# A change to a kernel

A Trainium2 kernel in Tile for eight cores. Each change is traced through the code before it is run; then its result is given, and at the end why.

## The reference

~~~python
import math
import jax
import jax.numpy as jnp
from jax import lax
import numpy as np
D_MODEL = 1024
BATCH = 1
SEQ = 512
DEPTH = 2
MEM_LEN = 256
GRID_W = 64
CHUNK = 128
Q_BLOCK = 128
EPS = 1e-6
GM_GROUPS = 4
GM_GROUP_DIM = 128
GM_WIDTH = GM_GROUPS * GM_GROUP_DIM
HEAD_DIM = 64
N_Q_HEADS = 8
N_KV_HEADS = 2
Q_PER_KV = N_Q_HEADS // N_KV_HEADS
ATT_WIDTH = N_Q_HEADS * HEAD_DIM
KV_WIDTH = N_KV_HEADS * HEAD_DIM
ROPE_THETA = 10000.0
MIX_WIDTH = GM_WIDTH + ATT_WIDTH
IN_WIDTH = 2 * GM_WIDTH + ATT_WIDTH + 2 * KV_WIDTH
SPLITS = (GM_WIDTH, 2 * GM_WIDTH, 2 * GM_WIDTH + ATT_WIDTH, 2 * GM_WIDTH + ATT_WIDTH + KV_WIDTH)
X_HEADS = 4
X_HEAD_DIM = D_MODEL // X_HEADS
N_EXPERTS = 16
EC_FACTOR = 2
EXPERT_FF = 1024
kernel_name = 'hybrid_gmlp_gqa_ec_encoder'
def rms_norm(x, g):
    xf = x.astype(jnp.float32)
    y = xf * lax.rsqrt(jnp.mean(xf * xf, axis=-1, keepdims=True) + EPS)
    return (y * g.astype(jnp.float32)).astype(x.dtype)
def axial_rope_tables(seq_len):
    rows = seq_len // GRID_W
    row_id = jnp.repeat(jnp.arange(rows, dtype=jnp.float32), GRID_W)
    col_id = jnp.tile(jnp.arange(GRID_W, dtype=jnp.float32), rows)
    n_pairs = HEAD_DIM // 4
    freqs = jnp.exp(-math.log(ROPE_THETA) * jnp.arange(n_pairs, dtype=jnp.float32) / n_pairs)
    ang = jnp.concatenate([row_id[:, None] * freqs[None, :], col_id[:, None] * freqs[None, :]], axis=-1)
    return jnp.cos(ang), jnp.sin(ang)
def apply_rope(x, cos, sin):
    b, s, h, d = x.shape
    xf = x.astype(jnp.float32).reshape(b, s, h, d // 2, 2)
    x0, x1 = xf[..., 0], xf[..., 1]
    c = cos[None, :, None, :]
    sn = sin[None, :, None, :]
    out = jnp.stack([x0 * c - x1 * sn, x0 * sn + x1 * c], axis=-1)
    return out.reshape(b, s, h, d).astype(x.dtype)
def gmlp_group(u, v, v_norm_g, w_s, b_s):
    b, s, _ = u.shape
    v = rms_norm(v, v_norm_g).reshape(b, s // CHUNK, CHUNK, GM_GROUPS, GM_GROUP_DIM)
    mixed = jnp.einsum('gij,bnjgc->bnigc', w_s, v) + b_s.T[None, None, :, :, None]
    return u * mixed.reshape(b, s, GM_WIDTH)
def gqa_group(q, k, v, q_norm_g, k_norm_g, cos, sin):
    b, s, _ = q.shape
    q = q.reshape(b, s, N_Q_HEADS, HEAD_DIM)
    k = k.reshape(b, s, N_KV_HEADS, HEAD_DIM)
    v = v.reshape(b, s, N_KV_HEADS, HEAD_DIM)
    q = apply_rope(rms_norm(q, q_norm_g), cos, sin) * (HEAD_DIM ** -0.5)
    k = apply_rope(rms_norm(k, k_norm_g), cos, sin)
    n_blk = s // Q_BLOCK
    q_blocks = q.reshape(b, n_blk, Q_BLOCK, N_KV_HEADS, Q_PER_KV, HEAD_DIM).transpose(1, 0, 3, 4, 2, 5)
    def attend(qb):
        sc = jnp.einsum('bkgqd,bskd->bkgqs', qb, k, preferred_element_type=jnp.float32)
        p = jax.nn.softmax(sc, axis=-1).astype(v.dtype)
        return jnp.einsum('bkgqs,bskd->bkgqd', p, v)
    o = lax.map(attend, q_blocks)
    return o.transpose(1, 0, 4, 2, 3, 5).reshape(b, s, ATT_WIDTH)
def memory_cross_attention(h, mem_n, w_q, w_kv, w_o):
    b, s, _ = h.shape
    m = mem_n.shape[1]
    q = (h @ w_q).reshape(b, s, X_HEADS, X_HEAD_DIM) * (X_HEAD_DIM ** -0.5)
    kv = (mem_n @ w_kv).reshape(b, m, 2, X_HEADS, X_HEAD_DIM)
    k, v = kv[:, :, 0], kv[:, :, 1]
    sc = jnp.einsum('bshd,bmhd->bhsm', q, k, preferred_element_type=jnp.float32)
    p = jax.nn.softmax(sc, axis=-1).astype(v.dtype)
    o = jnp.einsum('bhsm,bmhd->bshd', p, v).reshape(b, s, D_MODEL)
    return o @ w_o
def expert_choice_moe(h, w_router, w_gate, w_up, w_down):
    b, s, _ = h.shape
    cap = EC_FACTOR * s // N_EXPERTS
    logits = jnp.einsum('bsd,de->bse', h, w_router, preferred_element_type=jnp.float32)
    aff = jax.nn.softmax(logits, axis=-1)
    gates, idx = lax.top_k(aff.transpose(0, 2, 1), cap)
    b_ix = jnp.arange(b)[:, None, None]
    xs = h[b_ix, idx]
    a = jnp.einsum('becd,edf->becf', xs, w_gate)
    u = jnp.einsum('becd,edf->becf', xs, w_up)
    y = jnp.einsum('becf,efd->becd', jax.nn.silu(a) * u, w_down)
    y = y * gates[..., None].astype(y.dtype)
    return jnp.zeros_like(h).at[b_ix, idx].add(y)
def setup_float32(seed: int = 0) -> dict:
    key = jax.random.key(0)
    ks = jax.random.split(key, 24)
    def nrm(k, shape, scale):
        return jax.random.normal(k, shape, jnp.float32) * scale
    def gain(k, shape):
        return 1.0 + 0.05 * jax.random.normal(k, shape, jnp.float32)
    L, D = DEPTH, D_MODEL
    return {
        'x': nrm(ks[0], (BATCH, SEQ, D), 1.0),
        'mem': nrm(ks[1], (BATCH, MEM_LEN, D), 1.0),
        'mix_norm_g': gain(ks[2], (L, D)),
        'w_in': nrm(ks[3], (L, D, IN_WIDTH), D ** -0.5),
        'gm_v_norm_g': gain(ks[4], (L, GM_WIDTH)),
        'gm_w_s': nrm(ks[5], (L, GM_GROUPS, CHUNK, CHUNK), CHUNK ** -0.5),
        'gm_b_s': gain(ks[6], (L, GM_GROUPS, CHUNK)),
        'q_norm_g': gain(ks[7], (L, HEAD_DIM)),
        'k_norm_g': gain(ks[8], (L, HEAD_DIM)),
        'branch_norm_g': gain(ks[9], (L, 2, GM_WIDTH)),
        'w_out': nrm(ks[10], (L, MIX_WIDTH, D), MIX_WIDTH ** -0.5),
        'xattn_norm_g': gain(ks[11], (L, D)),
        'mem_norm_g': gain(ks[12], (D,)),
        'xattn_w_q': nrm(ks[13], (L, D, D), D ** -0.5),
        'xattn_w_kv': nrm(ks[14], (L, D, 2 * D), D ** -0.5),
        'xattn_w_o': nrm(ks[15], (L, D, D), D ** -0.5),
        'ffn_norm_g': gain(ks[16], (L, D)),
        'w_router': nrm(ks[17], (L, D, N_EXPERTS), D ** -0.5),
        'w_gate': nrm(ks[18], (L, N_EXPERTS, D, EXPERT_FF), D ** -0.5),
        'w_up': nrm(ks[19], (L, N_EXPERTS, D, EXPERT_FF), D ** -0.5),
        'w_down': nrm(ks[20], (L, N_EXPERTS, EXPERT_FF, D), EXPERT_FF ** -0.5),
        'final_norm_g': gain(ks[21], (D,)),
    }
def reference_float32(x, mem, mix_norm_g, w_in, gm_v_norm_g, gm_w_s, gm_b_s, q_norm_g, k_norm_g,
              branch_norm_g, w_out, xattn_norm_g, mem_norm_g, xattn_w_q, xattn_w_kv, xattn_w_o,
              ffn_norm_g, w_router, w_gate, w_up, w_down, final_norm_g):
    cos, sin = axial_rope_tables(x.shape[1])
    mem_n = rms_norm(mem, mem_norm_g)
    for l in range(DEPTH):
        h = rms_norm(x, mix_norm_g[l])
        proj = h @ w_in[l]
        u, v, q, k, vv = jnp.split(proj, SPLITS, axis=-1)
        gm = gmlp_group(jax.nn.gelu(u), jax.nn.gelu(v), gm_v_norm_g[l], gm_w_s[l], gm_b_s[l])
        at = gqa_group(q, k, vv, q_norm_g[l], k_norm_g[l], cos, sin)
        merged = jnp.concatenate([rms_norm(gm, branch_norm_g[l, 0]), rms_norm(at, branch_norm_g[l, 1])], axis=-1)
        x = x + merged @ w_out[l]
        x = x + memory_cross_attention(rms_norm(x, xattn_norm_g[l]), mem_n,
                                       xattn_w_q[l], xattn_w_kv[l], xattn_w_o[l])
        x = x + expert_choice_moe(rms_norm(x, ffn_norm_g[l]), w_router[l], w_gate[l], w_up[l], w_down[l])
    return rms_norm(x, final_norm_g)
_drawn_inputs = setup_float32
def setup_float32(seed=0):
    import zlib
    import numpy as np
    out = dict(_drawn_inputs(seed))
    spreads = {}
    factors = {'xattn_norm_g': 5.971, 'mem_norm_g': 5.861, 'ffn_norm_g': 2.703}
    for name, (base, spread) in spreads.items():
        noise = np.random.default_rng([zlib.crc32(name.encode()), seed]).standard_normal(out[name].shape)
        drawn = base * np.exp(spread * noise) if base else spread * noise
        out[name] = jnp.asarray(drawn.astype(out[name].dtype))
    for name, factor in factors.items():
        out[name] = (out[name] * factor).astype(out[name].dtype)
    return out
def setup_inputs():
    return {k: jnp.asarray(v).astype(jnp.bfloat16) for k, v in setup_float32(0).items()}
def reference(**inputs):
    out = reference_float32(**{k: v.astype(jnp.float32) for k, v in inputs.items()})
    return jax.tree.map(lambda v: v.astype(jnp.bfloat16), out)
~~~

## The kernel

This version passes the check below. Parts that the changes do not touch are left out, as marked.

~~~python
import math
import numpy as np
import concourse.bass as bass
import concourse.tile as tile
from concourse import mybir
D = mybir.dt
F32, F16, BF, F32R = D.float32, D.float16, D.bfloat16, D.float32r
I32 = D.int32
A = mybir.ActivationFunctionType
O = mybir.AluOpType
AX = mybir.AxisListType
G = [list(range(8))]
EPS = 1e-6
P = 128
# ... lines 15 to 25 left out
def _tables():
# ... lines 27 to 31 left out
    C = np.repeat(cs, 2, axis=1).T
    S = np.repeat(sn, 2, axis=1).T.copy()
# ... lines 34 to 44 left out
def kernel(tc, ins, outs):
# ... lines 46 to 49 left out
    V, S, T, Q = nc.vector, nc.scalar, nc.tensor, nc.sync
    st = {"set": None, "pre": None, "since": []}
    def nosync(frm, to):
        tc.add_manual_dep(frm.ins, to.ins.name, mybir.DependencyInfo(mybir.DependencyClass.NoSync, mybir.DependencyReason.DATA), reason="act table order")
# ... lines 54 to 61 left out
        st.update(set=name, pre=p, since=[])
    def act(out, in_, func, **kw):
        need = {A.Ln: EXP_SET, A.Exp: EXP_SET, A.Gelu_apprx_tanh: "gelu_apprx_tanh_and_others", A.Silu: "silu_and_others"}.get(func)
        if need:
            use_set(need)
        i = S.activation(out, in_, func, **kw)
        if need:
            nosync(i, st["pre"])
            st["since"].append(i)
        return i
    def mm(out, lhsT, rhs, start, stop, skip=False, **kw):
        return T.matmul(out, lhsT, rhs, start=start, stop=stop, skip_group_check=skip, **kw)
# ... lines 74 to 79 left out
    ):
        pid = nc.partition_id()
        def ps(shape, dtype=F32):
            return pp.tile(shape, dtype, tag="ps", name="ps")
# ... lines 84 to 90 stand in the diff
        rope_src = rope_d[:, :].rearrange("p (a t) -> p a t", a=2)
        gls = [cp.tile([64, 128], BF, name=f"gl{i}") for i in range(3)]
        rows, nrow = {}, [0, 0, 0]
        def gload(name, i, n, eng, parts):
# ... lines 95 to 102 left out
        S.dma_start(out=cst[:], in_=cst_d[:, :])
        for nm, key in (("qn", "q_norm_g"), ("kn", "k_norm_g")):
            src = ins[key][:, :].unsqueeze(1).broadcast_to([2, 2, 64])
            gload(nm, 1, 2, S, [(0, 2, 0, 128, src, ("l (s p) -> l s p", {"s": 2}))])
        gp = nc.gpsimd
        gp.dma_start(out=rope[:], in_=rope_src[:, :, bass.ds(pid * 64, 64)])
# ... lines 109 to 124 left out
        W, todo = {}, []
        def grab(src, n=1024):
# ... lines 127 to 132 left out
        def load_out(l):
            t = wp.tile([P, 8, 1024], BF, tag="w", name="w", bufs=NB)
            src = ins["w_out"][l]
# ... lines 136 to 143 left out
            t = wp.tile([P, 8, 256], BF, tag="wkv", name="wkv", bufs=2)
# ... lines 145 to 164 left out
        mem_in = xp.tile([P, 2, 1024], BF, tag="x2", name="mem_in")
# ... lines 166 to 170 left out
        gp.dma_start(out=ws[:], in_=ins["gm_w_s"][:, :, :, :].rearrange("l g i j -> i (l g) j"))
        bs = cp.tile([P, 8, 64], BF, name="bs")
        gp.dma_start(out=bs[:], in_=ins["gm_b_s"][:, :, :].rearrange("l g i -> (l g i)").unsqueeze(0).broadcast_to([P, 512]))
        wr = cp.tile([P, 16, 16], BF, name="wr")
        gp.dma_start(out=wr[:], in_=ins["w_router"][:, :, :].rearrange("l (k p) e -> p (l k) e", p=128))
        more(2)
        id32, blk32 = cst[:, 0:128], cst[:, 256:384]
        i2, upper, iota = cst[:, 384:448], cst[:, 448:512], cst[:, 512:513]
        def const(dtype, src, m, a, name, n=P):
            t = cp.tile([P, n], dtype, name=name)
            V.tensor_scalar(t[:], src[:, 0:n], m, a, op0=O.mult, op1=O.add)
# ... lines 182 to 187 stand in the diff
        xT = cp.tile([P, 8, 64], F32, name="xT")
        xps = ps([P, 8, 64], BF)
        for c in range(8):
            T.transpose(xps[:, c, :], x_in[:, c * 128 : c * 128 + 128], idbf[0:64, 0:64])
        V.tensor_copy(xT[:], xps[:])
        gT = [cp.tile([P, 64], F32, name=f"gT{i}") for i in range(3)]
        def gains(i):
            n = nrow[i]
            gps = ps([P, 64], BF)
# ... lines 197 to 210 stand in the diff
            V.tensor_copy(r["upi"][:], upper)
# ... lines 212 to 218 stand in the diff
            for i in range(8):
                T.transpose(wps[:, i, :], ws[:, i, :], idbf[0:64, 0:64])
            r["wst"] = cp.tile([P, 8, 64], BF, name="wst")
            V.tensor_copy(r["wst"][:], wps[:])
            return r
# ... lines 224 to 226 left out
        def exchange(stream, *parts):
            outs_ = [p[0] for p in parts]
            with tc.collective(replica_groups=G, shared_outs=outs_, sems=len(parts), stream=stream) as cc:
                incs = [cc.remote_dma_broadcast_einops(dst, src, remote_sem=s_, **kw) for s_, (dst, src, kw) in zip(cc.sems, parts)]
                for s_, inc, dst in zip(cc.sems, incs, outs_):
                    cc.wait_inc(s_, inc, acquire=[dst])
        def rstd_of(pst, n, tag):
            ln = wk([P, n], F32, tag + "ln")
            act(ln[:], pst, A.Ln, bias=eps[:])
            rs = wk([P, n], F32, tag)
# ... lines 237 to 243 stand in the diff
                mm(pst[:], ones[:], sq[:, c, :], c == 0, c == nch - 1)
            return pst
        def bc(ap, n):
            return ap.unsqueeze(1).broadcast_to([ap.shape[0], n, ap.shape[-1]])
        def gb(g, n=64):
            return g.unsqueeze(2).broadcast_to([g.shape[0], g.shape[1], n])
        def scaled(src, g, nch, ns, tag):
            if ns == 1:
                h = wk([P, nch, 64], F16, tag + "h")
                for a in range(0, nch, 4):
                    V.tensor_tensor(h[:, a : a + 4, :], src[:, a : a + 4, :], gb(g[:, a : a + 4]), op=O.mult)
                return [h]
            xg = wk([P, nch, 64], F32, "xg")
            hi = wk([P, nch, 64], F16, tag + "h")
            lo = wk([P, nch, 64], F16, tag + "l")
            for a in range(0, nch, 4):
                z = slice(a, a + 4)
                V.tensor_tensor(xg[:, z, :], src[:, z, :], gb(g[:, z]), op=O.mult)
                V.tensor_copy(hi[:, z, :], xg[:, z, :])
            for a in range(0, nch, 4):
                z = slice(a, a + 4)
                V.tensor_tensor(lo[:, z, :], xg[:, z, :], hi[:, z, :], op=O.subtract)
            return [hi, lo]
        def split2(src, shape, tag):
            hi, lo = wk(shape, F16, tag), wk(shape, F16, tag + "l")
# ... lines 269 to 271 left out
        def proj(out, lhs, hs, nk=8):
            n = nk * len(hs)
            i = 0
            for h in hs:
                for k in range(nk):
                    mm(out, lhs(k), h[:, k, :], i == 0, i == n - 1)
                    i += 1
        def proj_bank(out, nm, lhs, hs, ks, off=0):
            n = len(hs) * nm * len(ks)
            i = 0
            for h in hs:
                for m in range(nm):
                    for k in ks:
# ... lines 285 to 293 stand in the diff
                    for c in range(2):
                        fc = b * 4 + f
                        T.transpose(pt[:, f, c, :], mem_in[:, c, fc * 128 : fc * 128 + 128], idbf[:])
# ... lines 297 to 313 stand in the diff
            nh = 2 if l == 0 else 1
            pk = ps([P, 256])
            n = 8 * nh
            for i in range(n):
# ... lines 318 to 327 stand in the diff
                ks = [wk([P, 256], F16, "ks")]
                V.tensor_tensor(ks[0][:], pk[:], mrs[:], op=O.mult)
            vs = wk([P, 2, 128], F16, "vs")
            for c in range(2):
                S.activation(vs[:, c, :], pv[:, c, :], A.Copy, scale=mcol[:, c : c + 1])
            exchange("mem", *[(km[l][i][:], ks[i][:], {"repeat": "R p f -> S p R f"}) for i in range(2 - l)], (vm[l][:], vs[:], {"repeat": "R p c f -> S p R c f"}))
        def layer(l, mid):
# ... lines 335 to 342 stand in the diff
            def qk_norm(pq, n, g, tag):
                sq = wk([P, n, 64], F32R, tag + "sq")
                S.activation(sq[:], pq, A.Square)
                pms = ps([P, n, 64])
                mm(pms[:], b64r[:], sq[:], True, True)
                qg = wk([P, n, 64], F32, tag + "g")
                V.tensor_scalar(qg[:], pq, g, None, op0=O.mult)
                ms = wk([P, n, 64], F32, tag + "ms")
# ... lines 351 to 354 left out
                act(ms[:], ms[:], A.Exp, scale=-0.5)
                t1 = wk([P, n, 64], F32, tag + "t1")
                V.tensor_tensor(t1[:], qg[:], bc(rope[:, 0, :], n), op=O.mult)
                t2 = wk([P, n, 64], F32, tag + "t2")
# ... lines 359 to 368 stand in the diff
            kvs = wk([P, ns, 64], F16, "kvs")
            vva = xp.tile([P, 512], AT, tag="vva", name="vva")
            kva = [xp.tile([P, 512], F16, tag=f"kva{i}", name="kva") for i in range(ns)]
            if ns == 1:
                V.tensor_tensor(kvs[:], t1[:], ms[:], op=O.mult)
            else:
                V.tensor_tensor(t1[:], t1[:], ms[:], op=O.mult)
                V.tensor_copy(kvs[:, 0:1, :], t1[:])
# ... lines 377 to 423 stand in the diff
            for i in range(2):
                for kv in range(2):
                    h0 = kv * 64
# ... lines 427 to 431 left out
            for jp in range(2):
                for kv in range(2):
                    h0 = kv * 64
                    sT = ps([P, 2, 256])
                    for jj in range(2):
                        j = jp * 2 + jj
                        for n, (ki, qi) in enumerate(((0, 0), (0, 1), (1, 0))[: 2 * ns - 1]):
                            mm(sT[:, jj, :], ka[ki][h0 : h0 + 64, j * 128 : j * 128 + 128], qf[qi][h0 : h0 + 64, :, :], jj == 0 and n == 0, False, True)
                    for jj in range(2):
# ... lines 441 to 469 stand in the diff
            for g in range(4):
                T.transpose(pv2[:, g, :], vp[:, g, :, :], idA)
            vs = [wk([P, 4, 128], F16, f"vtk{i}") for i in range(ns)]
# ... lines 473 to 476 left out
            for g in range(4):
                for i, v in enumerate(vs):
                    mm(pmx[:, g, :], v[:, g, :], C["wst"][:, l * 4 + g, :], i == 0, i == ns - 1)
            gm = wk([P, 4, 64], F32, "gm")
# ... lines 481 to 494 stand in the diff
                V.tensor_tensor(q2[0][:], pq2[:], bc(rs[:], 8), op=O.mult)
            else:
# ... lines 497 to 503 stand in the diff
                    for o in range(2):
                        h = pr * 2 + o
                        mm(psx[o * 64 : o * 64 + 64, pr, :], q2[0][:, 2 * h + hf, :], km[l][0][:, 2 * h + hf, :], hf == 0, hf == 1)
# ... lines 507 to 513 left out
            for kc in range(2):
                for h in range(4):
                    for hf in range(2):
                        for ki, qi in ((0, 0), (0, 1), (1, 0))[: 2 * ns - 1]:
                            mm(psT[:, kc, h * 64 : h * 64 + 64], km[l][ki][:, 2 * h + hf, kc * 128 : kc * 128 + 128], q2[qi][:, 2 * h + hf, :], first, False, True)
                            first = False
# ... lines 520 to 526 stand in the diff
                mm(psm[:], C["one16"][:], px[:, kc, :], kc == 0, kc == 1)
            po2 = ps([P, 4, 2, 64])
            for h in range(4):
                for dh in range(2):
                    for kc in range(2):
                        mm(po2[:, h, dh, :], vm[l][:, 2 * h + dh, kc, :], px[:, kc, h * 64 : h * 64 + 64], kc == 0, kc == 1)
# ... lines 533 to 586 stand in the diff
            par = ps([P, 512])
            mm(par[:], blk32, da[:].rearrange("p r t -> p (r t)"), True, True)
            ar = wk([P, 512], F32, "qt1")
# ... lines 590 to 594 left out
            prk = ps([P, 512])
            mm(prk[:], C["blkb"][:], C["ccon"][:], True, False, True)
            gd = wk([P, 512], BF, "gd")
            V.tensor_tensor(gd[:], ar[:], thr[:].rearrange("p r t -> p (r t)"), op=O.is_lt)
            mm(prk[:], C["blkb"][:], gd[:], False, False, True)
            for n in range(7):
                R = 7 - n
# ... lines 602 to 604 left out
                R = n
                gu_ = wk([P, 512], BF, "gs", bufs=2)
                c1 = 64 * R + 64
# ... lines 608 to 682 stand in the diff
~~~

## The check

Each version is built for the chip and then run in the instruction-level simulator with its race detector on. The run must end, and the outputs must be finite and agree with the reference within bounds. A version can fail by a data race, a semaphore race, a deadlock, NaN or inf, wrong values, a read of memory that it has not written, or a refusal by the build. The simulator fills memory that was never written with NaN and refuses most reads of bytes that still belong to an earlier tile. Tile gives a tile its slot at its first write; tiles of one tag take their slots in the order in which the code first writes them, while other ready work may be reordered; a deadlock over slots is found when the kernel is built.

## Change 1, to the kernel above

~~~diff
--- before.py
+++ after.py
@@ -84,7 +84,7 @@
         def wk(shape, dtype, tag, bufs=1):
             return kp.tile(shape, dtype, tag=tag, name=tag, bufs=bufs)
         use_set(EXP_SET)
-        x_in = wk([64, 1024], BF, "vt")
+        x_in = wk([64, 1024], BF, "vo0")
         Q.dma_start(out=x_in[:], in_=ins["x"][0, :, :])
         cst = cp.tile([P, 513], F32, name="cst")
         rope = cp.tile([P, 2, 64], F32, name="rope")
@@ -182,6 +182,7 @@
             return t
         idbf = const(BF, id32, 1.0, 0.0, "idbf")
         o1024 = const(F32R, id32, 0.0, 1.0 / 1024, "o1024")
+        o512 = const(F32R, id32, 0.0, 1.0 / 512, "o512")
         b64r = const(F32R, blk32, 1.0 / 64, 0.0, "b64r")
         eps = cp.tile([P, 1], F32, name="eps")
         V.memset(eps[:], EPS)
@@ -197,14 +198,12 @@
             T.transpose(gps[:, 0:n], gls[i][0:n, :], idbf[0:n, 0:n])
             V.tensor_copy(gT[i][:, 0:n], gps[:, 0:n])
         gains(0)
-        gains(1)
         def gain(name, l, n):
             i, a = rows[name]
             return gT[i][:, a + l * n : a + l * n + n]
         def consts2():
             r = {}
             r["id16"] = const(F16, id32, 1.0, 0.0, "id16")
-            r["one32"] = const(F32, id32, 0.0, 1.0, "one32", n=64)
             r["blkb"] = const(BF, blk32, 1.0, 0.0, "blkb")
             r["halfb"] = const(BF, blk32, 0.5, 0.0, "halfb")
             r["upi"] = cp.tile([P, 64], I32, name="upi")
@@ -212,7 +211,9 @@
             r["ccon"] = cp.tile([P, 512], BF, name="ccon")
             for c in range(8):
                 V.memset(r["ccon"][:, c * 64 : c * 64 + 64], c * 0.5)
-            r["o512"] = const(F32R, id32, 0.0, 1.0 / 512, "o512")
+            r["b1024"] = const(BF, id32, 0.0, 1.0 / 1024, "b1024")
+            r["b512"] = const(BF, id32, 0.0, 1.0 / 512, "b512")
+            r["one128"] = const(F32, id32, 0.0, 1.0, "one128")
             r["negb"] = const(BF, id32, 0.0, -1.0, "negb")
             r["one16"] = const(F16, id32, 0.0, 1.0, "one16")
             wps = ps([P, 8, 64], BF)
@@ -237,7 +238,7 @@
             act(rs[:], ln[:], A.Exp, scale=-0.5)
             return rs
         def col_stats(src, nch, ones):
-            sq = wk([P, nch, 64], F32R, "sq", bufs=2)
+            sq = wk([P, nch, 64], ones.dtype, "sq")
             S.activation(sq[:], src, A.Square)
             pst = ps([P, 64])
             for c in range(nch):
@@ -285,9 +286,13 @@
                         mm(out[:, m, :], lhs(m, k), h[:, k - off, :], i == 0, i == n - 1, True)
                         i += 1
         def memory_norm():
+            ss = wk([P, 2], F32, "mss")
+            for c in range(2):
+                junk = wk([P, 1024], F16, "sq")
+                S.activation(junk[:], mem_in[:, c, :], A.Square, scale=1.0 / 32, accum_out=ss[:, c : c + 1])
+            mcol = rstd_of(ss[:], 2, "mcol")
             mh = xp.tile([P, 2, 8, 256], F16, tag="x3", name="mh")
             g = gain("mem", 0, 8)
-            pst = ps([P, 256])
             for b in range(2):
                 pt = ps([P, 4, 2, 128], BF)
                 for f in range(4):
@@ -297,17 +302,18 @@
                 ptv = pt[:].rearrange("p f c n -> p f (c n)")
                 for f in range(4):
                     fc = b * 4 + f
-                    sq = wk([P, 256], F32R, "gs", bufs=2)
-                    S.activation(sq[:], ptv[:, f, :], A.Square)
-                    mm(pst[:], o1024[:], sq[:], fc == 0, fc == 7)
                     S.activation(mh[:, 0, fc, :], ptv[:, f, :], A.Copy, scale=g[:, fc : fc + 1])
                     V.scalar_tensor_tensor(mh[:, 1, fc, :], ptv[:, f, :], g[:, fc : fc + 1], mh[:, 0, fc, :], op0=O.mult, op1=O.subtract)
-            mrs = rstd_of(pst[:], 256, "mrs")
-            pT = ps([P, 2, 128])
+            dm = wk([P, 2, 128], F32, "rz")
             for c in range(2):
-                T.transpose(pT[:, c, :], mrs[:, c * 128 : c * 128 + 128], id32)
-            mcol = wk([P, 2], F32, "mcol")
-            V.tensor_copy(mcol[:], pT[:, :, 0])
+                V.tensor_scalar(dm[:, c, :], id32, mcol[:, c : c + 1], None, op0=O.mult)
+            return mh, dm, mcol
+        def memory_row(mem):
+            mh, dm, mcol = mem
+            pb = ps([P, 256])
+            mm(pb[:], C["one128"][:], dm[:].rearrange("p c t -> p (c t)"), True, True)
+            mrs = cp.tile([P, 256], F32, name="mrs")
+            S.copy(mrs[:], pb[:])
             return mh, mrs, mcol
         def memory_kv(l, wkv, mem):
             mh, mrs, mcol = mem
@@ -318,10 +324,10 @@
                 mm(pk[:], wkv[:, i % 8, 0:128], mh[:, i // 8, i % 8, :], i == 0, i == n - 1)
             pv = ps([P, 2, 128])
             for c in range(2):
-                for i in range(n):
-                    mm(pv[:, c, :], mh[:, i // 8, i % 8, c * 128 : c * 128 + 128], wkv[:, i % 8, 128:256], i == 0, i == n - 1)
+                for i in range(8):
+                    mm(pv[:, c, :], mh[:, 0, i, c * 128 : c * 128 + 128], wkv[:, i, 128:256], i == 0, i == 7)
             if l == 0:
-                k32 = wk([P, 256], F32, "rz")
+                k32 = wk([P, 256], F32, "gd")
                 V.tensor_tensor(k32[:], pk[:], mrs[:], op=O.mult)
                 ks = split2(k32[:], [P, 256], "ks")
             else:
@@ -335,8 +341,16 @@
             ns = 2 if l == 0 else 1
             AT = F32 if l == 0 else F16
             wA, wB = W["qkv", l], W["uv", l]
-            pst = col_stats(xT[:], 8, o1024)
+            on1024, on512 = (o1024, o512) if l == 0 else (C["b1024"], C["b512"])
             hs = scaled(xT, gain("mix", l, 8), 8, ns, "h")
+            if l == 0:
+                pst = col_stats(xT[:], 8, on1024)
+            pk = ps([P, 1, 64])
+            pvv = ps([P, 64])
+            if l == 1:
+                proj(pk[:, 0, :], lambda k: wA[:, k, 512:640], hs)
+                proj(pvv[:], lambda k: wA[:, k, 640:768], hs)
+                pst = col_stats(xT[:], 8, on1024)
             rs = rstd_of(pst[:], 64, "rsx")
             e1 = wk([P, 64], F32, "e1")
             V.tensor_scalar(e1[:], pst[:], EPS, EPS * EPS, op0=O.mult, op1=O.add)
@@ -359,10 +373,10 @@
                 V.tensor_tensor(t2[:], psw[:], bc(rope[:, 1, :], n), op=O.mult)
                 V.tensor_tensor(t1[:], t1[:], t2[:], op=O.add)
                 return t1, ms
-            pk = ps([P, 1, 64])
-            proj(pk[:, 0, :], lambda k: wA[:, k, 512:640], hs)
-            pvv = ps([P, 64])
-            proj(pvv[:], lambda k: wA[:, k, 640:768], hs)
+            if l == 0:
+                proj(pk[:, 0, :], lambda k: wA[:, k, 512:640], hs)
+                proj(pvv[:], lambda k: wA[:, k, 640:768], hs)
+                gains(1)
             t1, ms = qk_norm(pk[:], 1, gain("kn", l, 1), "k")
             vvs = wk([P, 64], AT, "vvs")
             V.tensor_tensor(vvs[:], pvv[:], rs[:], op=O.mult)
@@ -377,47 +391,61 @@
                 V.tensor_tensor(kvs[:, 1:2, :], t1[:], kvs[:, 0:1, :], op=O.subtract)
             gat = {"repeat": "R p f -> S p (R f)"}
             exchange("kv", (vva[:], vvs[:], gat), *[(kva[i][:], kvs[:, i, :], gat) for i in range(ns)])
-            pq = ps([P, 4, 64])
-            for i in range(8 * ns):
-                for c in range(4):
-                    for s in range(2):
-                        k, a = i % 8, s * 256 + c * 64
-                        mm(pq[s * 64 : s * 64 + 64, c, :], wA[:, k, a : a + 64], hs[i // 8][:, k, :], i == 0 and c == 0, i == 8 * ns - 1 and c == 3, True)
-            t1, ms = qk_norm(pq[:], 4, gain("qn", l, 1), "q")
-            qf = [wk([P, 4, 64], F16, f"qf{i}") for i in range(ns)]
-            if ns == 1:
-                V.tensor_tensor(qf[0][:], t1[:], ms[:], op=O.mult)
+            qf = []
+            def do_q():
+                pq = ps([P, 4, 64])
+                for i in range(8 * ns):
+                    for c in range(4):
+                        for s in range(2):
+                            k, a = i % 8, s * 256 + c * 64
+                            mm(pq[s * 64 : s * 64 + 64, c, :], wA[:, k, a : a + 64], hs[i // 8][:, k, :], i == 0 and c == 0, i == 8 * ns - 1 and c == 3, True)
+                t1, ms = qk_norm(pq[:], 4, gain("qn", l, 1), "q")
+                qf.extend(wk([P, 4, 64], F16, f"qf{i}") for i in range(ns))
+                if ns == 1:
+                    V.tensor_tensor(qf[0][:], t1[:], ms[:], op=O.mult)
+                else:
+                    V.tensor_tensor(t1[:], t1[:], ms[:], op=O.mult)
+                    V.tensor_copy(qf[0][:], t1[:])
+                    V.tensor_tensor(qf[1][:], t1[:], qf[0][:], op=O.subtract)
+            def do_uv():
+                pgv = ps([P, 4, 64])
+                proj_bank(pgv, 4, lambda m, k: wB[:, k, 512 + m * 128 : 640 + m * 128], hs, range(8))
+                pgu = ps([P, 4, 64])
+                proj_bank(pgu, 4, lambda m, k: wB[:, k, m * 128 : m * 128 + 128], hs, range(8))
+                gv = wk([P, 4, 64], F32, "gv")
+                V.tensor_tensor(gv[:], pgv[:], bc(rs[:], 4), op=O.mult)
+                gu = wk([P, 4, 64], F32, "gu")
+                V.tensor_tensor(gu[:], pgu[:], bc(rs[:], 4), op=O.mult)
+                act(gv[:], gv[:], A.Gelu_apprx_tanh)
+                act(gu[:], gu[:], A.Gelu_apprx_tanh)
+                if l == 0:
+                    C.update(consts2())
+                    gains(2)
+                pgs = col_stats(gv[:], 4, on512)
+                rv = rstd_of(pgs[:], 64, "rsv")
+                vn = wk([P, 4, 64], AT, "vn")
+                V.tensor_tensor(vn[:], gv[:], bc(rv[:], 4), op=O.mult)
+                va = xp.tile([P, 8, 256], AT, tag="x1", name="va")
+                exchange("va", (va[:], vn[:].rearrange("p g t -> p (g t)"), {"repeat": "R p f -> S p R f"}))
+                return va, gu
+            if l == 0:
+                do_q()
+                va, gu = do_uv()
             else:
-                V.tensor_tensor(t1[:], t1[:], ms[:], op=O.mult)
-                V.tensor_copy(qf[0][:], t1[:])
-                V.tensor_tensor(qf[1][:], t1[:], qf[0][:], op=O.subtract)
-            pgv = ps([P, 4, 64])
-            proj_bank(pgv, 4, lambda m, k: wB[:, k, 512 + m * 128 : 640 + m * 128], hs, range(8))
-            pgu = ps([P, 4, 64])
-            proj_bank(pgu, 4, lambda m, k: wB[:, k, m * 128 : m * 128 + 128], hs, range(8))
-            gv = wk([P, 4, 64], F32, "gv")
-            V.tensor_tensor(gv[:], pgv[:], bc(rs[:], 4), op=O.mult)
-            gu = wk([P, 4, 64], F32, "gu")
-            V.tensor_tensor(gu[:], pgu[:], bc(rs[:], 4), op=O.mult)
-            act(gv[:], gv[:], A.Gelu_apprx_tanh)
-            act(gu[:], gu[:], A.Gelu_apprx_tanh)
-            if l == 0:
-                C.update(consts2())
-                gains(2)
-            pgs = col_stats(gv[:], 4, C["o512"])
-            rv = rstd_of(pgs[:], 64, "rsv")
-            vn = wk([P, 4, 64], AT, "vn")
-            V.tensor_tensor(vn[:], gv[:], bc(rv[:], 4), op=O.mult)
-            va = xp.tile([P, 8, 256], AT, tag="x1", name="va")
-            exchange("va", (va[:], vn[:].rearrange("p g t -> p (g t)"), {"repeat": "R p f -> S p R f"}))
+                va, gu = do_uv()
+                do_q()
             more(2)
+            mid(0)
             ka = kva
             idA = id32 if l == 0 else C["id16"][:]
             pvt = ps([P, 4, 128], AT)
             for j in range(4):
                 T.transpose(pvt[:, j, :], vva[:, j * 128 : j * 128 + 128], idA)
-            vt = wk([P, 4, 128], AT, "vt")
-            V.tensor_copy(vt[:], pvt[:])
+            vo = [wk([P, 4, 128], AT, f"vo{kv}") for kv in range(2)]
+            for kv in range(2):
+                a, b = kv * 64, 64 - kv * 64
+                V.tensor_scalar(vo[kv][:, :, b : b + 64], bc(id32[:, 0:64], 4), 0.0, 1.0, op0=O.mult, op1=O.add)
+                V.tensor_copy(vo[kv][:, :, a : a + 64], pvt[:, :, a : a + 64])
             mx = wk([P, 4], BF, "mx")
             dg = wk([P, 4, 128], BF, "dg")
             pt = [wk([P, 4, 256], AT, f"pt{kv}") for kv in range(2)]
@@ -441,29 +469,7 @@
                         for i in range(2):
                             mm(sT[:, jj, i * 128 : i * 128 + 128], C["negb"][:], dg[:, kv * 2 + i, :], False, jj == 1 and i == 1, True)
                     act(pt[kv][:, jp * 2 : jp * 2 + 2, :], sT[:], A.Exp, scale=0.125)
-            po = ps([P, 256])
-            pz = ps([P, 256])
-            on = C["one32"][:] if l == 0 else C["one16"][:, 0:64]
-            for dst, lw in ((pz, lambda j, h: on), (po, lambda j, h: vt[:, j, h : h + 64])):
-                for j in range(4):
-                    for kv in range(2):
-                        h0 = kv * 64
-                        mm(dst[h0 : h0 + 64, :], lw(j, h0), pt[kv][:, j, :], j == 0, j == 3)
-            rz = wk([P, 256], F32, "rz")
-            act(rz[:], pz[:], A.Ln)
-            act(rz[:], rz[:], A.Exp, scale=-1.0)
-            at = wk([P, 4, 64], F32, "at")
-            V.tensor_tensor(at[:].rearrange("p c t -> p (c t)"), po[:], rz[:], op=O.mult)
-            def branch(src, g, k0, tag):
-                pb = col_stats(src[:], 4, C["o512"])
-                hb = scaled(src, g, 4, ns, "mg" + tag)
-                rb = rstd_of(pb[:], 64, "rb" + tag)
-                pw = ps([P, 8, 64])
-                proj_bank(pw, 8, lambda m, k: W["out", l][:, k, m * 128 : m * 128 + 128], hb, range(k0, k0 + 4), off=k0)
-                u = wk([P, 8, 64], F32, "xg")
-                V.tensor_tensor(u[:], pw[:], bc(rb[:], 8), op=O.mult)
-                V.tensor_tensor(xT[:], xT[:], u[:], op=O.add)
-            mid(0)
+            mid(1)
             vp = wk([P, 4, 2, 64], AT, "vp")
             V.tensor_copy(vp[:].rearrange("p g r t -> p r g t"), va[:, bass.ds((pid // 2) * 2, 2), :].rearrange("p r (g t) -> p r g t", g=4))
             pv2 = ps([P, 4, 128], AT)
@@ -481,14 +487,39 @@
             V.tensor_tensor(gm[:], pmx[:], gb(gain("gv", l, 4)), op=O.mult)
             V.tensor_tensor(gm[:], gm[:], bs[:, l * 4 : l * 4 + 4, :], op=O.add)
             V.tensor_tensor(gm[:], gm[:], gu[:], op=O.mult)
+            po = [ps([P, 256]) for _ in range(2)]
+            for kv in range(2):
+                for j in range(4):
+                    mm(po[kv][:], vo[kv][:, j, :], pt[kv][:, j, :], j == 0, j == 3)
+            rz = wk([P, 256], F32, "rz")
+            for kv in range(2):
+                a, b = kv * 64, 64 - kv * 64
+                act(rz[a : a + 64, :], po[kv][b : b + 64, :], A.Ln)
+            act(rz[:], rz[:], A.Exp, scale=-1.0)
+            at = wk([P, 4, 64], F32, "at")
+            for kv in range(2):
+                a = kv * 64
+                V.tensor_tensor(at[a : a + 64].rearrange("p c t -> p (c t)"), po[kv][a : a + 64, :], rz[a : a + 64, :], op=O.mult)
+            def branch(src, g, k0, tag):
+                pb = col_stats(src[:], 4, on512)
+                hb = scaled(src, g, 4, ns, "mg" + tag)
+                rb = rstd_of(pb[:], 64, "rb" + tag)
+                pw = ps([P, 8, 64])
+                proj_bank(pw, 8, lambda m, k: W["out", l][:, k, m * 128 : m * 128 + 128], hb, range(k0, k0 + 4), off=k0)
+                u = wk([P, 8, 64], F32, "xg")
+                V.tensor_tensor(u[:], pw[:], bc(rb[:], 8), op=O.mult)
+                V.tensor_tensor(xT[:], xT[:], u[:], op=O.add)
             branch(gm, gain("bg", l, 4), 0, "g")
             branch(at, gain("ba", l, 4), 4, "a")
             more()
-            pst = col_stats(xT[:], 8, o1024)
             hs = scaled(xT, gain("xat", l, 8), 8, ns, "h")
+            pq2 = ps([P, 8, 64])
+            if l == 0:
+                pst = col_stats(xT[:], 8, on1024)
+            proj_bank(pq2, 8, lambda m, k: W["q", l][:, k, m * 128 : m * 128 + 128], hs, range(8))
+            if l == 1:
+                pst = col_stats(xT[:], 8, on1024)
             rs = rstd_of(pst[:], 64, "rsx")
-            pq2 = ps([P, 8, 64])
-            proj_bank(pq2, 8, lambda m, k: W["q", l][:, k, m * 128 : m * 128 + 128], hs, range(8))
             more()
             if ns == 1:
                 q2 = [wk([P, 8, 64], F16, "q2")]
@@ -497,7 +528,6 @@
                 q32 = wk([P, 8, 64], F32, "xg")
                 V.tensor_tensor(q32[:], pq2[:], bc(rs[:], 8), op=O.mult)
                 q2 = split2(q32[:], [P, 8, 64], "q2")
-            mid(1)
             psx = ps([P, 2, 256])
             for pr in range(2):
                 for hf in range(2):
@@ -520,7 +550,7 @@
             for kc in range(2):
                 for pr in range(2):
                     mm(psT[:, kc, pr * 128 : pr * 128 + 128], C["negb"][:], dg2[:, pr, :], False, kc == 1 and pr == 1, True)
-            px = wk([P, 2, 256], F16, "px")
+            px = wk([P, 2, 256], F16, "gm")
             act(px[:], psT[:], A.Exp, scale=1.0 / 16)
             psm = ps([P, 256])
             for kc in range(2):
@@ -533,54 +563,67 @@
             rz2 = wk([P, 4, 64], F32, "rz")
             act(rz2[:], psm[:].rearrange("p (h t) -> p h t", h=4), A.Ln)
             act(rz2[:], rz2[:], A.Exp, scale=-1.0)
-            ox = wk([P, 4, 2, 64], F16, "ox")
+            ox = wk([P, 4, 2, 64], F16, "at")
             V.tensor_tensor(ox[:], po2[:], rz2[:].unsqueeze(2).broadcast_to([P, 4, 2, 64]), op=O.mult)
             oxv = ox[:].rearrange("p h d t -> p (h d) t")
             pwo = ps([P, 8, 64])
             proj_bank(pwo, 8, lambda m, k: W["o", l][:, k, m * 128 : m * 128 + 128], [oxv], range(8))
             V.tensor_tensor(xT[:], xT[:], pwo[:], op=O.add)
             more()
-            mid(2)
-            def token_stats():
-                sqd = wk([P, 8, 128], F32R, "pt1")
-                S.activation(sqd[:, :, 0:64], xT[:], A.Square)
-                gp.tensor_tensor(sqd[:, :, 64:128], xT[:], xT[:], op=O.mult)
+            def token_stats(lo):
                 pcol = ps([P, 2])
-                for k in range(8):
-                    mm(pcol[:], sqd[:, k, :], o1024[:, 0:2], k == 0, k == 7)
+                if lo:
+                    sqb = wk([P, 8, 64], BF, "sq")
+                    S.activation(sqb[:], xT[:], A.Square)
+                    for k in range(8):
+                        for o in range(2):
+                            mm(pcol[o * 64 : o * 64 + 64, :], sqb[:, k, :], C["b1024"][:, 0:2], k == 0, k == 7)
+                else:
+                    sqd = wk([P, 8, 128], F32R, "pt1")
+                    S.activation(sqd[:, :, 0:64], xT[:], A.Square)
+                    gp.tensor_tensor(sqd[:, :, 64:128], xT[:], xT[:], op=O.mult)
+                    for k in range(8):
+                        mm(pcol[:], sqd[:, k, :], o1024[:, 0:2], k == 0, k == 7)
                 return rstd_of(pcol[:, 0:1], 1, "rst")
-            def token_major(h, dtype, rcol, idt, tag):
-                pht = ps([64, 1024], dtype)
+            def token_major(h, dtype, rcol, idt, tag, after=(), pdt=F16):
+                pht = [ps([64, 512], pdt) for _ in range(2)]
                 for c in range(8):
-                    T.transpose(pht[:, c * 128 : c * 128 + 128], h[:, c, :], idt)
-                ht = wk([64, 1024], dtype, tag)
-                V.tensor_scalar(ht[:, 0:512], pht[:, 0:512], rcol[0:64, :], None, op0=O.mult)
-                S.activation(ht[:, 512:1024], pht[:, 512:1024], A.Copy, scale=rcol[0:64, :])
+                    T.transpose(pht[c // 4][:, c % 4 * 128 : c % 4 * 128 + 128], h[:, c, :], idt)
+                ht = [wk([64, 512], dtype, tag + str(n)) for n in range(2)]
+                i = [
+                    V.tensor_scalar(ht[0][:], pht[0][:], rcol[0:64, :], None, op0=O.mult),
+                    S.activation(ht[1][:], pht[1][:], A.Copy, scale=rcol[0:64, :]),
+                ]
+                for a, b in zip(i, after):
+                    nosync(a, b)
                 return ht
             TS["stats"], TS["major"] = token_stats, token_major
             hs = scaled(xT, gain("ffn", l, 8), 8, 2, "h")
-            rcol = token_stats()
             plg = ps([P, 16])
-            for i, h in enumerate(hs):
+            def logits(i):
                 for k in range(8):
                     for o in range(2):
-                        mm(plg[o * 64 : o * 64 + 64, :], h[:, k, :], wr[:, l * 8 + k, :], k == 0 and i == 0, k == 7 and i == 1)
+                        mm(plg[o * 64 : o * 64 + 64, :], hs[i][:, k, :], wr[:, l * 8 + k, :], k == 0 and i == 0, k == 7 and i == 1)
+            logits(0)
+            rcol = token_stats(l == 1)
+            logits(1)
             nmx = wk([P, 1], F32, "nmx")
             V.tensor_reduce(nmx[:], plg[:], axis=AX.X, op=O.max, negate=True)
             V.tensor_tensor(nmx[:], nmx[:], rcol[:], op=O.mult)
             ex = wk([P, 16], F32, "ex")
             sm = wk([P, 1], F32, "sm")
-            act(ex[:], plg[:], A.Exp, scale=rcol[:], bias=nmx[:], accum_out=sm[:])
+            a_ex = act(ex[:], plg[:], A.Exp, scale=rcol[:], bias=nmx[:], accum_out=sm[:])
             V.reciprocal(sm[:], sm[:])
             af = wk([P, 8], F32, f"af{l}")
             ev = ex[:].rearrange("p (s e) -> p e s", e=2)
             for o in range(2):
                 V.tensor_scalar(af[o * 64 : o * 64 + 64, :], ev[o * 64 : o * 64 + 64, o, :], sm[o * 64 : o * 64 + 64, :], None, op0=O.mult)
-            V.tensor_scalar(af[:].bitcast(I32), af[:].bitcast(I32), -2, None, op0=O.bitwise_and)
+            a_af = V.tensor_scalar(af[:].bitcast(I32), af[:].bitcast(I32), -2, None, op0=O.bitwise_and)
             exchange("ac", (ac[l][:], af[:], {"rearrange": "R p S -> S p R"}))
-            ht = token_major(hs[0], F16, rcol, C["id16"][:], "vp")
-            ha = xp.tile([P, 4, 1024], F16, tag="x2", name="ha")
-            exchange("ha", (ha[:], ht[:], {"repeat": "R (j p) f -> S (R p) j f", "sizes": {"j": 4, "p": 16}}))
+            ht = token_major(hs[0], F16, rcol, C["id16"][:], "ht", (a_af, a_ex))
+            ha = xp.tile([P, 2, 4, 512], F16, tag="x2", name="ha")
+            exchange("ha", *[(ha[:, n], ht[n][:], {"repeat": "R (j p) f -> S (R p) j f", "sizes": {"j": 4, "p": 16}}) for n in range(2)])
+            mid(2)
             acl = ac[l]
             da = wk([P, 8, 64], F32, "qg")
             V.tensor_tensor(da[:], bc(i2, 8), gb(acl[:]), op=O.mult)
@@ -608,75 +651,92 @@
                 S.activation(gu_[:, c1:512], ar[:, c1:512], A.Sign, scale=-1.0, bias=up[:, R : R + 1])
                 mm(prk[:, c1:512], C["halfb"][:], gu_[:, c1:512], False, n == 6, True)
             dt_ = wk([P, 512], F16, "gu")
-            V.tensor_scalar(dt_[:].rearrange("p (j r q) -> p r j q", j=4, r=8), prk[:].rearrange("p (r j q) -> p r j q", j=4, r=8), iota, None, op0=O.is_equal)
-            pdd = ps([P, 4, 128], F16)
-            for j in range(4):
-                T.transpose(pdd[:, j, :], dt_[:, j * 128 : j * 128 + 128], C["id16"][:])
+            pr4 = prk[:].rearrange("p (r j q) -> p r j q", j=4, r=8)
+            dt4 = dt_[:].rearrange("p (j r q) -> p r j q", j=4, r=8)
             dd = wk([P, 4, 128], F16, "gv")
-            V.tensor_copy(dd[:], pdd[:])
-            xs = wk([P, 8, 128], F16, "vt")
+            for b in range(2):
+                z2 = slice(2 * b, 2 * b + 2)
+                V.tensor_scalar(dt4[:, :, z2, :], pr4[:, :, z2, :], iota, None, op0=O.is_equal)
+                pdd = ps([P, 2, 128], F16)
+                for j in range(2):
+                    T.transpose(pdd[:, j, :], dt_[:, (2 * b + j) * 128 : (2 * b + j) * 128 + 128], C["id16"][:])
+                S.copy(dd[:, z2, :], pdd[:])
+            xs = wk([P, 8, 128], F16, "vo0")
             for hf in range(2):
                 pxs = ps([P, 4, 128])
                 for c in range(4):
                     dc = hf * 4 + c
                     for j in range(4):
-                        mm(pxs[:, c, :], ha[:, j, dc * 128 : dc * 128 + 128], dd[:, j, :], j == 0, j == 3)
+                        mm(pxs[:, c, :], ha[:, hf, j, c * 128 : c * 128 + 128], dd[:, j, :], j == 0, j == 3)
                 (V.tensor_copy if hf == 0 else S.copy)(xs[:, hf * 4 : hf * 4 + 4, :], pxs[:])
             gsc = wk([P, 512], BF, "gd")
             gate = wk([P, 1], F32, "gate")
             V.scalar_tensor_tensor(gsc[:], prk[:], iota, ar[:], op0=O.is_equal, op1=O.mult, accum_out=gate[:])
             z = wk([P, 8, 128], F16, "pt1")
+            sl = wk([P, 8, 64], F32, "qg")
             for e in range(2):
-                pa_, pu_ = ps([P, 8, 64]), ps([P, 8, 64])
-                for dst, w in ((pa_, W["w_gate", e, l]), (pu_, W["w_up", e, l])):
-                    proj_bank(dst, 8, lambda m, k: w[:, k, m * 128 : m * 128 + 128], [xs[:, :, e * 64 : e * 64 + 64]], range(8))
+                wg, wu = W["w_gate", e, l], W["w_up", e, l]
+                xe = [xs[:, :, e * 64 : e * 64 + 64]]
+                pg = ps([P, 8, 64])
+                proj_bank(pg, 8, lambda m, k: wg[:, k, m * 128 : m * 128 + 128], xe, range(8))
+                act(sl[:], pg[:], A.Silu)
+                for b in range(2):
+                    pu = ps([P, 4, 64])
+                    proj_bank(pu, 4, lambda m, k: wu[:, k, (4 * b + m) * 128 : (4 * b + m) * 128 + 128], xe, range(8))
+                    V.tensor_tensor(z[:, 4 * b : 4 * b + 4, e * 64 : e * 64 + 64], sl[:, 4 * b : 4 * b + 4, :], pu[:], op=O.mult)
                 more(2)
-                sl = wk([P, 8, 64], F32, "qg")
-                act(sl[:], pa_[:], A.Silu)
-                V.tensor_tensor(z[:, :, e * 64 : e * 64 + 64], sl[:], pu_[:], op=O.mult)
-            y = wk([P, 1024], F16, "pt0")
-            pa = xp.tile([P, 2, 8, 256], F16, tag="x1", name="pa")
-            pt_ = xp.tile([P, 2, 8, 4, 64], F16, tag="x3", name="pt_")
-            for n in range(2):
-                py = ps([P, 512])
-                for k in range(8):
-                    for e in range(2):
-                        mm(py[e * 64 : e * 64 + 64, :], z[:, k, e * 64 : e * 64 + 64], W["w_down", e, l][:, k, n * 512 : n * 512 + 512], k == 0, k == 7)
-                V.tensor_scalar(y[:, n * 512 : n * 512 + 256], py[:, 0:256], gate[:], None, op0=O.mult)
-                S.activation(y[:, n * 512 + 256 : n * 512 + 512], py[:, 256:512], A.Copy, scale=gate[:])
-                for c4 in range(4):
-                    c = n * 4 + c4
-                    pc = ps([P, 512])
-                    mm(pc[:], y[:, c * 128 : c * 128 + 128], dt_[:].rearrange("p (j r q) -> p r j q", j=4, r=8), True, True)
-                    (V.tensor_copy if c % 2 == 0 else S.copy)(pt_[:, n, :, c4, :], pc[:].rearrange("p (s t) -> p s t", s=8))
+            pa = xp.tile([P, 8, 512], F16, tag="x1", name="pa")
+            pt_ = xp.tile([P, 8, 8, 64], F16, tag="x3", name="pt_")
+            pav = pa[:].rearrange("p s f -> p (s f)")
+            ptv = pt_[:].rearrange("p s c t -> p (s c t)")
+            pieces = []
+            ya = wk([P, 4, 256], F16, "pt0")
+            for c0, c1 in ((0, 4), (4, 6), (6, 8)):
+                nch = c1 - c0
+                src = ptv[:, c0 * 512 : c1 * 512]
+                dst = pav[:, c0 * 512 : c1 * 512].rearrange("p (s f) -> p s f", s=8)
+                pieces.append((dst, src, {"rearrange": "R p (S f) -> S p R f"}, c0, nch))
+                sv = src.rearrange("p (s c t) -> p s c t", s=8, c=nch)
+                for b in range(c0 // 2, c1 // 2):
+                    py = ps([P, 256])
+                    for k in range(8):
+                        for e in range(2):
+                            mm(py[e * 64 : e * 64 + 64, :], z[:, k, e * 64 : e * 64 + 64], W["w_down", e, l][:, k, b * 256 : b * 256 + 256], k == 0, k == 7)
+                    y = ya[:, b, :]
+                    if b % 2 == 0:
+                        V.tensor_scalar(y, py[:], gate[:], None, op0=O.mult)
+                    else:
+                        S.activation(y, py[:], A.Copy, scale=gate[:])
+                    for i in range(2):
+                        c = 2 * b + i
+                        pc = ps([P, 512])
+                        mm(pc[:], y[:, i * 128 : i * 128 + 128], dt4, True, True)
+                        (V.tensor_copy if i == 0 else S.copy)(sv[:, :, c - c0, :], pc[:].rearrange("p (s t) -> p s t", s=8))
             more(2)
-            exchange("pa", *[(pa[:, n], pt_[:, n].rearrange("p s c t -> p (s c t)"), {"rearrange": "R p (S f) -> S p R f"}) for n in range(2)])
-            psum = ps([P, 512])
-            for n in range(2):
+            exchange("pa", *[p[:3] for p in pieces])
+            for dst, src, kw, c0, nch in pieces:
+                psum = ps([P, nch, 64])
                 for R in range(8):
-                    mm(psum[:, n * 256 : n * 256 + 256], C["id16"][:], pa[:, n, R, :], R == 0, R == 7)
-                V.tensor_tensor(xT[:, 4 * n : 4 * n + 4, :], xT[:, 4 * n : 4 * n + 4, :], psum[:, n * 256 : n * 256 + 256].rearrange("p (c t) -> p c t", c=4), op=O.add)
+                    mm(psum[:], C["id16"][:], dst[:, R, :], R == 0, R == 7)
+                V.tensor_tensor(xT[:, c0 : c0 + nch, :], xT[:, c0 : c0 + nch, :], psum[:], op=O.add)
         C, TS, M = {}, {}, {}
         def mid0(i):
             if i == 0:
                 M["m"] = memory_norm()
+            if i == 1:
+                M["m"] = memory_row(M["m"])
                 memory_kv(0, wkvs[0], M["m"])
-            if i == 1:
+            if i == 2:
                 memory_kv(1, wkvs[1], M["m"])
         layer(0, mid0)
         layer(1, lambda i: None)
-        yo = wk([P, 8, 64], F32, "xg")
-        V.tensor_tensor(yo[:], xT[:], gb(gain("fin", 0, 8)), op=O.mult)
-        rcol = TS["stats"]()
-        pht = [ps([64, 512]) for _ in range(2)]
-        ysb = wk([64, 1024], BF, "vp")
+        yo = wk([P, 8, 64], F16, "hh")
+        gf = gain("fin", 0, 8)
+        for a, b in ((0, 4), (4, 6), (6, 8)):
+            V.tensor_tensor(yo[:, a:b, :], xT[:, a:b, :], gb(gf[:, a:b]), op=O.mult)
+        rcol = TS["stats"](True)
+        ysb = TS["major"](yo, BF, rcol, C["id16"][:], "ht", pdt=F16)
         oa = wp.tile([64, 2, 8, 512], BF, tag="w", name="w", bufs=NB)
-        for n in range(2):
-            for c in range(4):
-                T.transpose(pht[n][:, c * 128 : c * 128 + 128], yo[:, n * 4 + c, :], id32)
-            f = n * 512
-            V.tensor_scalar(ysb[:, f : f + 256], pht[n][:, 0:256], rcol[0:64, :], None, op0=O.mult)
-            S.activation(ysb[:, f + 256 : f + 512], pht[n][:, 256:512], A.Copy, scale=rcol[0:64, :])
-        exchange("fin", *[(oa[:, n], ysb[:, n * 512 : n * 512 + 512], {"repeat": "R p f -> S p R f"}) for n in range(2)])
+        exchange("fin", *[(oa[:, n], ysb[n][:], {"repeat": "R p f -> S p R f"}) for n in range(2)])
         for n in range(2):
             Q.dma_start(out=outs[0][0].rearrange("(r p) f -> p r f", p=64)[:, :, n * 512 : n * 512 + 512], in_=oa[:, n])
~~~

### Trace

1. Hunks in order.
- `x_in` moves to tag `vo0`. `o512` moves up front, and `gains(1)` and `one32` leave their places. `b1024`, `b512` and `one128` are added.
- `col_stats` takes `ones.dtype` and one `sq` buffer.
- `memory_norm` takes its sums from `accum_out`. `memory_row` is new and `mrs` goes to `cp`. `pv` uses only the high half, and `k32` goes to tag `gd`.
- In layer 1 the k/v projections precede the statistics. `do_q` and `do_uv` are closures, swapped in layer 1.
- `mid(0)` and `mid(1)` come earlier, `mid(2)` later.
- Attention uses `vo[kv]`, two `po` banks, and `rz` written across partition halves.
- `px` goes to tag `gm`, `ox` to tag `at`. `token_stats` gains a BF path.
- `token_major` makes two tiles, and `ha` becomes [P,2,4,512].
- `dd` is built in two halves, the up projection too. `pa` is sent in three pieces. The final output uses F16 and `token_major`.

2. Does each new constant exist before its first read? `on1024, on512 = (o1024, o512) if l == 0 else (...)` evaluates `C["b1024"]` only in layer 1. `C.update(consts2())` ran inside layer 0's `do_uv`. `memory_row` reads `C["one128"]` at `mid(1)`, which stands after `do_uv` in layer 0. 1/1024 and 1/512 are powers of two, exact in BF. Nothing printed still reads `one32`.

3. Does anything read `gT[1]` before `gains(1)`? The printed `gload(nm, 1, 2, S, ...)` puts `qn` and `kn` there, and `gains(1)` stands just before `qk_norm(pk[:], 1, gain("kn", l, 1), "k")`. The only gain read earlier is `mix`. Its group is set in lines left out, so that point rests on an unseen line. The others (`mem`, `gv`, `bg`, `ba`, `xat`, `ffn`, `fin`) come after all three calls.

4. Memory norm. `scale=1.0/32` before Square gives a sum of x²/1024, the mean, in the F32 `ss`; both columns are written before `rstd_of(ss[:], 2, "mcol")`. Token c·128+p sits at partition p, column c. `dm[p,c,t] = id32[p,t]·mcol[p,c]`; ones(128×128) times it gives `pb[m, c*128+t] = mcol[t,c]`, the row needed by `pk`. As lhsT and rhs, F32 with F32 is consistent.

5. Can `dm` in tag `rz` block? It is first written at `mid(0)` and last read in `memory_row` at `mid(1)`. The next `rz` tile is written after `mid(1)`. `k32` moved to `gd`, whose next user is in the ranking. `junk` in `sq` is 1024·2 = 2048 bytes, equal to an F32R [8,64]. With one `sq` buffer, each user's matmuls or accumulation end before the next writer; no later step holds an `sq` tile while another is needed. No slot cycle follows.

6. The x tags. `mem_in` (x2) is last read in `memory_norm`, before `ha`. `mh` (x3) is last read in `memory_kv(1)` at `mid(2)`, now after the `ha` exchange but before `pt_` is written. `va` (x1) is read for `vp` before `pa`. All orders hold.

7. Layer 1 reorder. `pk` and `pvv` are filled from `hs`, which needs no `rs`; `pst` follows, then `rs`, then `vvs` reads `rs`. `do_uv` reads `rs` and the mix `hs`; `do_q` reads `hs`. The next `hs` comes from `scaled(... "xat" ...)`, after both. `qf.extend(...)` fills the list before the score loop. `gu` stays live through `do_q`, whose printed tags start with `q`; no clash with `gu`. Table loads are chained by `nosync` in `act`, in emission order.

8. Attention, kv=0: a=0, b=64. `vo[0][:, :, 64:128]` is 0·id+1 = 1 and columns 0 to 63 are V of head 0. So `po[0]` rows 0..63 hold the weighted sum and rows 64..127 the sum of p. `act(rz[0:64], po[0][64:128], A.Ln)` reads partitions 64.. and writes 0..63. For kv=1, a=64, b=0, so `rz[64:128]` comes from `po[1][0:64]`. Both halves are written before the full Exp. Is the shifted partition legal? An operand is one start address with a shared channel count, as the Trainium skill's SBUF page says, so input and output may start at different quadrants; here each start is 0 or 64. `at[a:a+64]` multiplies matching partitions. Each group has its own bank, and `j == 0` starts it over all 128 rows.

9. Space by tag. `px` is 2·256·2 = 1024 bytes, equal to `gm` 4·64·4; `ox` equals `at`. `gm` and `at` are last read in their `branch` calls, before `px` and `ox`. Gains are `vo1` 2048, `ht0`/`ht1` 2048 and about 1 KiB of constants; losses are an `sq` buffer of 2048, `px`, `ox`, and `mrs` scratch. Growth is near zero.

10. Logits. `logits(0)` opens `plg` with `k == 0 and i == 0` per half, `token_stats` fills `pcol`, and `logits(1)` closes. Does `pcol`'s start clear `plg`'s bits? `plg` is live, so it has another bank; the Trainium skill's PSUM page limits a first-matmul clear to the bank containing the output. In the BF path each `o` half writes other quadrants of `pcol`. All 128 rows of `rcol` are written.

11. `token_major`: eight transposes into two F16 [64,512] tiles, c=0 to `[0][0:128]`, c=3 to `[0][384:512]`, c=7 to `[1][384:512]`. `nosync(a, b)` follows the argument order of `nosync(i, st["pre"])`, so it points at earlier instructions on the same engine, `a_af` and `a_ex`; no cycle. The read `ha[:, hf, j, c*128...]` matches dc = hf·4+c.

12. Dispatch. `dt4[:, :, z2, :]` writes j=0,1 then 2,3, that is columns 0..255 then 256..511 of `dt_`. The transposes of half b read (2b+j)·128, inside what was written. `gsc` still reads `prk` afterwards.

13. Pieces. (0,4): columns 0..2047, f=256; (4,6): 2048..3071, f=128; (6,8): 3072..4095. Each `sv` fills s, c and t completely: b=0,1, then 2, then 3. Source `(S f)` agrees with `(s c t)`. Receivers sum `dst[:, R, :]`, nch·64 columns, into `psum` [P,nch,64], then add into `xT[:, c0:c0+nch]`. Each tuple keeps its own `src`. Three parts give three semaphores.

14. `sl` is one tile for both experts; e=1's Silu overwrites it after e=0's multiplies, a tracked dependency. `z` gets 4b..4b+3 for both b. `ya` (pt0) is 2048 bytes inside a 4096-byte slot; the earlier `pt[0]` was consumed by `po`.

15. Precision. `pv` drops the low half of `mh`, an error near 2^-12 relative beside F16 `vs`. Layer 1 squares in BF average over 512 or 1024 terms. Layer 0 keeps F32R statistics and split scores, where expert selection is most exposed. Final `yo` in F16 exceeds the BF output precision.

16. Weighing: no printed access lacks a writer and no tag order closes a cycle. The riskiest new access is the half-swapped `rz` write, closed by the loop over both `kv` before the full Exp. Remaining doubt lies in the unseen group of `mix`, and in rounding that could flip a token in the top-k choice. The forecast is a pass.

Verdict before the run: it passes the check (chance of passing: 80 in 100).

### Result

The version gave wrong values.

~~~text
AssertionError: relative error 3.959871e-02 > 2e-2
assert 0.03959871438105034 < 0.02
~~~

## Trying a fix

The relative error over the output is 0.0396 against a bound of 0.02: finite, and small for a misplaced tile, so rounding that moves a token across a router's cut is the likely cause. Layer 0 kept `mh` as an F16 value plus its remainder, since its result feeds both top-k choices. The change made `pv` read only `mh[:, 0]` over `range(8)`, where n = 8 * nh = 16 matmuls ran in layer 0. Gains near 5.9 make V dominate `xT` and make layer 1's softmax sharp, which amplifies the lost remainder. BF statistics in layer 1 average 512 or 1024 rounded squares and only rescale a token, so their share is smaller. Layer 0's V needs the second half again; `pk` still reads it, so it is ready.

~~~diff
--- before.py
+++ after.py
@@ -325,6 +325,6 @@
             pv = ps([P, 2, 128])
             for c in range(2):
-                for i in range(8):
-                    mm(pv[:, c, :], mh[:, 0, i, c * 128 : c * 128 + 128], wkv[:, i, 128:256], i == 0, i == 7)
+                for i in range(n):
+                    mm(pv[:, c, :], mh[:, i // 8, i % 8, c * 128 : c * 128 + 128], wkv[:, i % 8, 128:256], i == 0, i == n - 1)
             if l == 0:
                 k32 = wk([P, 256], F32, "gd")
~~~

Layer 0 again sums 16 matmuls per column half and layer 1 sums 8, each group with one start and one stop. No tile, slot or exchange changes, so no new race or space is involved. The lost remainder of V returns before either router. The risk left is that the BF squares of layer 1, also in `token_stats`, move a close choice by themselves, which would need F32R there. Chance of passing: 66 in 100.

The patched version passed the check.

The two runs differ only in V's remainder, so with the change's other roundings in place its loss is what broke the bound; whether it would do so alone was not run. That a token moved across a cut is inferred and was not shown, and the patched version was not run on a chip. The patch cures the fault and adds no order. It gives up the saving of 16 matmuls in layer 0, eight for each of the two values of `c`. BF statistics stay, and their smaller share was estimated, not measured.

## Why change 1 failed

The deciding rule comes from the code: top-k is discontinuous, so a small error can move a near-tie and change a whole token's output. Before the change, `i // 8` took V's matmuls over both halves of `mh`. No order or memory rule is involved. A chip would drop the same term; whether a choice flips there is not known.

The trace in hindsight. Step 15 went wrong. It named the dropped half, then set it aside: "an error near 2^-12 relative beside F16 `vs`". An existing rounding of similar size was taken to make a second one harmless. Its sentence "Layer 0 keeps F32R statistics and split scores, where expert selection is most exposed" is no defence, because layer 0's V also reaches the router and its memory operand was no longer split.

The printed code showed the path. `memory_kv(0, ...)` fills `vm[0]`, then come `po2`, `ox` and `pwo`, which is added to `xT`. `scaled(xT, gain("ffn", l, 8), 8, 2, "h")` then feeds `logits`. The factor 5.861 makes V large, and K in the same function still used both halves. The exact flip needs the inputs' numbers, but the exposed path did not.

Step 16 did name the top-k flip as a doubt, without linking it to V. The patched version keeps the other reduced precision that step 15 lists.

To carry over. When a change lowers the precision of a value upstream of a top-k choice, as by dropping the low half of a split operand, follow that value to the router's logits and weigh it against near-ties there, not against neighbouring roundings.
